# A change to a kernel

A Trainium2 kernel in raw Bass. Each change is traced through the code before it is run; then its result is given, and at the end why.

## The inputs

From the reference program:

~~~python
D_MODEL = 1024
BATCH = 1
SEQ = 512
DEPTH = 1
MIX_WIDTH = D_MODEL
A_HEADS = 4
A_DV = MIX_WIDTH // 2 // A_HEADS
A_DK = A_DV // 2
B_HEADS = 4
B_DV = MIX_WIDTH // 2 // B_HEADS
B_DK = B_DV // 2
A_QK = A_HEADS * A_DK
A_V = A_HEADS * A_DV
B_QK = B_HEADS * B_DK
B_V = B_HEADS * B_DV
GLA_RANK = 16
GLA_GATE_TEMP = 16.0
CONV_W = 3
D_FF = 2816
CHUNK = 64
EPS = 1e-6
IN_WIDTHS = (2 * A_QK, A_V, A_V, 4 * A_HEADS, B_QK, B_QK, B_V, B_V, 2 * GLA_RANK)
IN_COLS = 2 * A_QK + A_V + A_V + 4 * A_HEADS + B_QK + B_QK + B_V + B_V + 2 * GLA_RANK
DEPTH_2 = 2
N_EVEN = (DEPTH_2 + 1) // 2
N_ODD = DEPTH_2 // 2
MEM_LEN = 256
XA_HEADS = 4
XA_HEAD_DIM = D_MODEL // XA_HEADS
POOL_W = D_MODEL // 2
POOL_WINDOWS = (2, 4, 8, 16)
N_POOL_GROUPS = len(POOL_WINDOWS)
POOL_GROUP = POOL_W // N_POOL_GROUPS
CONV_W_2 = D_MODEL // 2
CONV_K = 31
MLA_HEADS = 16
QK_NOPE = 64
QK_ROPE = 32
V_HEAD = 64
Q_LORA = 384
KV_LORA = 256
ROPE_THETA = 10000.0
Q_BLOCK = 128
FFN_CONV_K = 3
NEG = -1e30
def setup_inputs(seed=0):
    out = dict(first_inputs(seed))
    for name, value in second_inputs(seed + 1).items():
        if name != "x":
            out[name + "_2"] = value
    return out
def setup_inputs(seed=0):
    import zlib
    import numpy as np
    out = dict(_drawn_inputs(seed))
    spreads = {}
    factors = {'mlstm_conv_b': 3.42,
     'gla_b': 8.0,
     'ffn_conv_b': 4.706,
     'norm_mix_g_2': 8.0,
     'norm_xa_g_2': 8.0,
     'norm_mem_g_2': 8.0,
     'norm_ffn_g_2': 8.0,
     'ffn_conv_b_2': 8.0,
     'pool_scale_2': 8.0,
     'conv_dw_b_2': 22.59,
     'conv_ln_g_2': 21.65,
     'conv_ln_b_2': 30.372,
     'mla_q_norm_g_2': 8.0,
     'mla_kv_norm_g_2': 8.0,
     'final_norm_g_2': 8.419}
    for name, (base, spread) in spreads.items():
        noise = np.random.default_rng([zlib.crc32(name.encode()), seed]).standard_normal(out[name].shape)
        drawn = base * np.exp(spread * noise) if base else spread * noise
        out[name] = __import__('jax').numpy.asarray(drawn.astype(out[name].dtype))
    for name, factor in factors.items():
        out[name] = (out[name] * factor).astype(out[name].dtype)
    return out
~~~

## The kernel

This version passes the check below. Parts that the changes do not touch are left out, as marked.

~~~python
import numpy as np
import concourse.bass as bass
from concourse import mybir
from contextlib import ExitStack
F32 = mybir.dt.float32
F32R = mybir.dt.float32r
I32 = mybir.dt.int32
ALU = mybir.AluOpType
ACT = mybir.ActivationFunctionType
AX = mybir.AxisListType
P = 128
S = 512
D = 1024
KD = D // P
NB = S // P
MEM = 256
# ... lines 17 to 19 left out
RING = 4
# ... lines 21 to 74 left out
SEQ = []
# ... lines 76 to 95 left out
POS = {_key: _i for _i, _key in enumerate(SEQ)}
MEMORY = [POS[_n, _i] for _n in ("a_o", "b_r") for _i in range(4)]
GATES = len(MEMORY)
# ... lines 99 to 168 left out
TILE0, _at = {}, 0
for _n, _ in TILES:
    if _n not in TILE0:
        TILE0[_n] = _at
        _at += sum(len(_c) for _m, _c in TILES if _m == _n)
BANK, TURN, TILE_DONE = [0] * _at, [0] * _at, [None] * _at
# ... lines 175 to 199 left out
NORMS = ["mix_pre", "ffn_pre", "mem0", "mix2_0", "mem1", "xa0", "ffn2_0", "mix2_1", "xa1", "ffn2_1"]
# ... lines 201 to 210 left out
POSTS = {"post0": ("w_out", (("norm_b", 2), ("w_out", 6))), "post1": ("ff0_d2", (("ff0_d2", 2), ("ff0_d2", 5)))}
def key_tile(i):
    return TILE0["mem_k0a"] + i // 2 if i < 4 else TILE0["mem_k0b"] + i - 4
def program(nc, x_t, mem_t, positions, weights, pool_w, gla_w2, vecs, consts, masks, out):
    ctx = ExitStack()
    with ctx:
# ... lines 217 to 225 left out
        XT = at("XT", [P, KD, S])
        hn_at = place[0]
        hnH = at("hnH", [P, KD, S], F32R)
        hnL = at("hnL", [P, KD, S], F32R)
# ... lines 230 to 233 left out
        MIX = at("MIX", [P, KD, S])
# ... lines 235 to 246 left out
        ssq = at("ssq", [P, S])
        sq = at("sq", [P, 2, S])
# ... lines 249 to 357 left out
        def v(name, i=0):
            return VT[:, VEC[name] + i:VEC[name] + i + 1]
        def c(name, w=P):
            return CT[:, CONST[name]:CONST[name] + w]
        ident, ones, past, future = c("ident"), c("ones"), c("past"), c("future")
# ... lines 363 to 368 left out
        tile_done = sem("tile_done")
# ... lines 370 to 375 left out
        hi_ready, hn_ready = sem("hi_ready"), sem("hn_ready")
# ... lines 377 to 380 left out
        def sig(name):
            if name not in named:
                named[name] = sem(name)
            return named[name]
        def tile_wait(eng, n):
            kind, count = TILE_DONE[n]
            eng.wait_ge(unit_done if kind == "unit" else tile_done, count)
        def gone_wait(eng, n):
            eng.wait_ge(evacuated[BANK[n]], TURN[n] + 1)
        def free(ins, n):
            ins.then_inc(evacuated[BANK[n]], 1)
        def psum(n):
            return bank[BANK[n]]
# ... lines 394 to 397 left out
        def fresh_bank(post, c_):
            name, m = POSTS[post][1][c_ % 2]
# ... lines 400 to 405 left out
                    gone_wait(eng, TILE0[f"s{i // 2}"] + j)
        NORM = {n: i for i, n in enumerate(NORMS)}
        WIDTH = {n: w for n, _, w in UNITS}
        COUNT = {n: k for n, k, _ in UNITS}
        LAST = {n: max(POS[n, i] for i in range(k)) + 1 for n, k, _ in UNITS}
        block = ctx.enter_context(nc.Block())
        runs = []
# ... lines 413 to 419 stand in the diff
        @block.sync
        def _(sp):
            def load(u, slot, w):
                sp.dma_start(raw[:, slot, 0:w], weights[u, :, 0:w]).then_inc(loaded[slot], 16)
            def exchange():
                for i in range(4):
                    gone_wait(sp, TILE0["a_qk"] + i)
# ... lines 427 to 430 left out
            for u0, n, w, kind, ahead in runs:
                i0 = 0
                if u0 == POS["b_qk", 0]:
                    exchange()
                while i0 < n and (u0 + i0 < RING or (n - i0) % RING):
                    if u0 + i0 >= RING:
                        sp.wait_ge(split, u0 + i0 - RING + 1)
                    if u0 + i0 < 3:
                        for c_ in ((0,), (1,), range(2, KD))[u0 + i0]:
                            sp.dma_start(XT[:, c_, :], x_t[c_ * P:c_ * P + P, :]).then_inc(x_in[c_], 16)
                    load(u0 + i0 + ahead, (u0 + i0) % RING, w)
                    if u0 + i0 == 2:
                        sp.dma_start(CT[:, :], consts).then_inc(tables_in, 16)
                        sp.dma_start(W2[:, :, :], gla_w2).then_inc(tables_in, 16)
                    if u0 + i0 == RING - 1:
                        sp.dma_start(MASK[:, :, :], masks).then_inc(sig("level_masks"), 16)
                    i0 += 1
                if i0 < n:
                    with sp.Fori(0, (n - i0) // RING) as i:
                        for j in range(RING):
                            u = u0 + i0 + j
                            sp.wait_ge(split, i * RING + (u - RING + 1))
                            load(i * RING + (u + ahead), u % RING, w)
            sp.wait_ge(out_done, 16 * KD)
        @block.gpsimd
        def _(pool):
# ... lines 457 to 460 left out
            def split_lead():
# ... lines 462 to 470 left out
                for to, at_ in parts:
                    ins = nc.gpsimd.tensor_tensor(lo[:, :, to], src[:, :, at_], hi[:, :, to].bitcast(F32), ALU.subtract)
                ins.then_inc(split, 1)
            def split_unit(u, slot, turn, w):
# ... lines 475 to 477 left out
                pool.wait_ge(hi_split, u - skipped[0] + 1)
                nc.gpsimd.tensor_tensor(wL[:, slot, 0:w], raw[:, slot, 0:w], wH[:, slot, 0:w].bitcast(F32),
                                        ALU.subtract).then_inc(split, 1)
            def probabilities(h):
                for t, b, _, o in SCORE_AT:
                    probs = EM[:, h % 2, b, 0:(b + 1) * P]
                    if o != 2:
# ... lines 485 to 495 stand in the diff
                            slot = (u0 + j) % RING
                            pool.wait_ge(sig("memory_hi"), i * RING + (taken[0] + j + 1))
                            nc.gpsimd.tensor_tensor(wL[:, slot, 0:w], raw[:, slot, 0:w],
                                                    wH[:, slot, 0:w].bitcast(F32), ALU.subtract).then_inc(split, 1)
                    skipped[0] += n
                    taken[0] += n
                    continue
                while i0 < n and (u0 + i0 < RING or (n - i0) % RING):
                    u = u0 + i0
# ... lines 505 to 511 left out
                if i0 < n:
                    with pool.Fori(0, (n - i0) // RING) as i:
                        for j in range(RING):
                            u = u0 + i0 + j
# ... lines 516 to 518 left out
        def _(pe):
            mm = nc.tensor.matmul
            def claim(n):
                if TURN[n] > 0:
                    pe.wait_ge(evacuated[BANK[n]], TURN[n])
            def three(out_, aH, aL, bH, bL, first, last):
                mm(out_, aH, bH, start=first, stop=False)
                mm(out_, aH, bL, start=False, stop=False)
# ... lines 527 to 533 stand in the diff
                    if k == 0:
                        pe.wait_ge(split, u + 1)
                        claim(n)
                    cut = slice(k * P, k * P + P)
                    last = three(psum(n)[:, 0:cols], wH[:, u % RING, cut], wL[:, u % RING, cut],
                                 bH[:, k, :], bL[:, k, :], k == 0, k == kd - 1)
                    if k == kd - 1:
# ... lines 541 to 548 stand in the diff
                            part(i, k)
                    if at_ in after:
                        after[at_]()
            def project_natural(name, aH, aL, kd, blocks, tile0, u0, units, after={}):
                for i in range(units):
                    u = u0 + i
                    pe.wait_ge(split, u + 1)
                    ks = [k for k in (2 * i, 2 * i + 1) if k < kd]
                    for b in range(blocks):
# ... lines 558 to 561 left out
                        for k in ks:
                            cut = slice((k - 2 * i) * S, (k - 2 * i) * S + S)
                            last = three(psum(n)[:, :], aH[:, k, tok], aL[:, k, tok], wH[:, u % RING, cut],
                                         wL[:, u % RING, cut], k == 0, k == kd - 1)
                    last.then_inc(unit_done, 1)
                    if i in after:
                        after[i]()
            def row_sums(n, norm, cols=S):
                pe.wait_ge(sq_used, SQ_END[norm])
                claim(n)
                mm(psum(n)[:, 0:cols], ones, ssq[:, 0:cols], start=True, stop=True).then_inc(tile_done, 1)
            def col_sums(n, norm, blocks=NB):
                pe.wait_ge(sq_used, SQ_END[norm])
                claim(n)
                for b in range(blocks):
                    last = mm(psum(n)[:, b:b + 1], ssq[:, b * P:b * P + P], ones[:, 0:1], start=True, stop=True)
                last.then_inc(tile_done, 1)
            def memory_key(i):
                u, n = POS["mem_k0", i], key_tile(i)
# ... lines 581 to 591 left out
            def feed_forward(f, norm):
                for t, chunks in enumerate(THIRDS):
                    if t == 0:
                        project(f"ff{f}_gu0", hnH, hnL, ready=lambda k: wait_hn(norm, k), lead=3 if f == 0 else 2,
                                after={3 if f == 0 else 1: lambda: row_sums(TILE0[f"row_sum_f{f}"], norm)})
                    else:
                        project(f"ff{f}_gu{t}", hnH, hnL)
                    project(f"ff{f}_d{t}", actH, actL, kd=chunks, lead=2,
                            after={3: lambda: row_sums(TILE0["mem_sums"], "mem", MEM)} if (f, t) == (0, 0) else {},
                            ready=lambda k: gone_wait(pe, TILE0[f"ff{f}_gu{t}"] + 2 * k + 1))
# ... lines 602 to 625 left out
            def gate_columns():
# ... lines 627 to 632 left out
                last.then_inc(tile_done, 1)
            def cumulate():
# ... lines 635 to 644 left out
                last.then_inc(tile_done, 1)
            def gate_rows():
                gone_wait(pe, TILE0["cum"])
                for i, src in enumerate((aN, bN)):
# ... lines 649 to 652 left out
                    last.then_inc(tile_done, 1)
# ... lines 654 to 670 left out
            def score_tiles(h):
# ... lines 672 to 674 left out
                for j in range(0, NB, 2):
# ... lines 676 to 678 left out
                    mm(psum(n)[:, :], qkA[rows, 2 + h // 2, j * P:j * P + P], qkA[rows, h // 2, :], start=True,
                       stop=True).then_inc(tile_done, 1)
                    mm(psum(n + 1)[:, :], qkO[other, h // 2, 1, j * P + P:j * P + 2 * P], qkO[other, h // 2, 0, :],
                       start=True, stop=True).then_inc(tile_done, 1)
            def spread_max(i):
# ... lines 684 to 686 left out
                mm(psum(n)[:, :], ident[0:8, h + 4 * d:h + 4 * d + 1].broadcast_to([8, P]), rowM[:, d, :], start=True,
                   stop=True).then_inc(tile_done, 1)
            def guard_columns():
# ... lines 690 to 695 left out
                last.then_inc(tile_done, 1)
# ... lines 697 to 701 left out
            def value_block(b):
# ... lines 703 to 713 left out
                if b < NB - 1:
                    last.then_inc(tile_done, 1)
            def weigh(i):
                h, d = i // 2, i % 2
                weights_wait(pe, i)
                for g in range(2):
# ... lines 720 to 727 left out
                    last.then_inc(tile_done, 1)
            def log_gate(i):
# ... lines 730 to 732 left out
                mm(psum(n)[:, :], W2[:, i // 2, (i % 2) * P:(i % 2) * P + P], lrT[:, :], start=True, stop=True)\
                    .then_inc(tile_done, 1)
# ... lines 735 to 760 left out
            def turn_head(h):
# ... lines 762 to 766 left out
                last.then_inc(tile_done, 1)
            def head_sum(h):
# ... lines 769 to 771 left out
                mm(psum(n)[:, :], ones, sq[:, h % 2, :], start=True, stop=True).then_inc(tile_done, 1)
            for cc in range(2):
                for lev in range(10):
# ... lines 775 to 779 left out
                    for half in range(2 if lev == 9 else 1):
                        for hh in range(2):
                            claim(tile0 + (2 * hh + half if lev == 9 else hh))
                        for j in ((2 * half, 2 * half + 1) if lev == 9 else range(NB)):
                            for hh in range(2):
                                rows = slice(64 * hh, 64 * hh + 64)
                                n = tile0 + (2 * hh + half if lev == 9 else hh)
                                q_, k_ = (qkB[rows, 0, cc], qkB[rows, 1, cc]) if lev == 0 else \
# ... lines 788 to 794 left out
                                last = mm(to, k_[:, j * P:j * P + P], of, start=True, stop=True)
                                if j == (2 * half + 1 if lev == 9 else NB - 1):
                                    last.then_inc(tile_done, 1)
                    if cc == 1 and lev in (1, 3, 5, 7):
                        turn_head(lev // 2)
                for hh in range(2):
# ... lines 801 to 807 left out
                    for j in range(NB):
                        mm(psum(n)[:, j * P:j * P + P], val[j], Pd[:, hh, j, :], start=(j == 0), stop=False)
                    for j in range(NB):
                        mm(psum(n)[:, (j ^ 1) * P:(j ^ 1) * P + P], val[j], P1[:, hh, j, :], start=False, stop=False)
                    for j in range(NB):
                        to = slice(256, 512) if j < 2 else slice(0, 256)
                        last = mm(psum(n)[:, to], val[j], P2[:, hh, j, :], start=False, stop=(j == NB - 1))
                    last.then_inc(tile_done, 1)
            head_sum(0)
            head_sum(1)
            def mixed_ready(k):
                if k == 2:
                    head_sum(2)
                    head_sum(3)
                gone_wait(pe, TILE0["y_turn"] + k if k < 4 else TILE0["norm_b"] + k - 4)
# ... lines 823 to 831 stand in the diff
            post_sums("post1")
            for i in (1, 2, 3):
                memory_key(i)
            def cross_attention(l):
                norm = f"xa{l}"
                project(f"xq{l}", hnH, hnL, ready=lambda k: wait_hn(norm, k), lead=2,
                        after={1: lambda: row_sums(TILE0[f"row_sum_x{l}"], norm)})
                base = TILE0[f"xatt{l}"]
                def scores(h):
                    for pair in range(2):
# ... lines 842 to 844 left out
                        for q in range(2):
                            tok = slice((2 * pair + q) * P, (2 * pair + q) * P + P)
                            for k in range(2):
                                last = mm(psum(n)[:, q * MEM:q * MEM + MEM], qX[:, 2 * h + k, tok],
                                          KT[l][:, 2 * h + k, :], start=(k == 0), stop=(k == 1))
                        last.then_inc(tile_done, 1)
                def turn(h):
                    for pair in range(2):
# ... lines 853 to 859 left out
                        last.then_inc(tile_done, 1)
                def values(h):
                    gone_wait(pe, xtile(base, "t", h, 1))
                    for f in range(2):
                        n = xtile(base, "o", h, f)
                        claim(n)
                        for m in range(2):
                            last = mm(psum(n)[:, :], VM[l][:, m, h * 256 + f * P:h * 256 + f * P + P],
                                      PX[:, h % 2, m, :], start=(m == 0), stop=(m == 1))
                        last.then_inc(tile_done, 1)
                scores(0)
                for h in range(3):
                    scores(h + 1)
                    turn(h)
                    if h > 0:
                        values(h - 1)
                turn(3)
# ... lines 877 to 883 stand in the diff
                n = TILE0["pool"] + g
                pe.wait_ge(sig("pooled"), g + 1)
                claim(n)
                mm(psum(n)[:, :], pwt[:, g, :], pooled[:, g, :], start=True, stop=True).then_inc(tile_done, 1)
            def memory_values(l, g, after={}):
                project_natural(f"mem_v{l}", memH[l], memL[l], KD, 2, TILE0[f"mem_v{l}"] + 2 * g,
                                POS[f"mem_v{l}", 4 * g], 4, after=after)
            def conv_mean():
# ... lines 892 to 895 left out
                mm(psum(n)[:, :], ones, cvb[:, 1, :], start=True, stop=False)
                mm(psum(n)[:, :], ones, ssq[:, :], start=False, stop=True).then_inc(tile_done, 1)
            def conv_variance():
                n = TILE0["ln_var"]
                claim(n)
                for c_ in range(4):
                    pe.wait_ge(sig("ln_sq"), c_ + 1)
                    last = mm(psum(n)[:, :], ones, cvsq[:, c_, :], start=(c_ == 0), stop=(c_ == 3))
                last.then_inc(tile_done, 1)
# ... lines 905 to 907 left out
            memory_values(0, 1, after={2: lambda: pool_group(0)})
            project("mem_k1", memH[1], memL[1], cols=MEM, ready=lambda k: wait_hn("mem1", k), lead=2,
                    after={1: lambda: pool_group(1), 5: lambda: pool_group(2)})
            memory_values(1, 0, after={1: lambda: pool_group(3)})
            memory_values(1, 1, after={1: conv_mean})
            def out_pairs(pairs, half, ks):
                for k in ks:
# ... lines 915 to 918 left out
                    for i in pairs:
                        u = POS["pc_out", 3 * half + i]
# ... lines 921 to 971 left out
            def latent_sum(name, squares, counts):
# ... lines 973 to 977 left out
                last.then_inc(tile_done, 1)
# ... lines 979 to 992 left out
            last.then_inc(tile_done, 1)
# ... lines 994 to 998 left out
            last.then_inc(tile_done, 1)
            latent_sum("q_sum", [sqQ[:, i, :] for i in range(3)], (3, 4, 5))
            def turn_positions(b):
# ... lines 1002 to 1005 left out
                last.then_inc(tile_done, 1)
# ... lines 1007 to 1023 left out
            for b in range(NB):
# ... lines 1025 to 1034 left out
                if b < NB - 1:
                    last.then_inc(tile_done, 1)
# ... lines 1037 to 1048 left out
            def later_value(b):
# ... lines 1050 to 1057 left out
                last.then_inc(unit_done if b == NB - 1 else tile_done, 1)
            def att_scores(h):
# ... lines 1060 to 1062 left out
                for t, b, c0, o in SCORE_AT:
# ... lines 1064 to 1069 left out
                    if o != 1:
                        last.then_inc(tile_done, 1)
            def att_turn(h):
                for t in range(3):
                    claim(TILE0["turn"] + 3 * h + t)
                for _, b, _, o in SCORE_AT:
                    pe.wait_ge(sig("m_probs"), 4 * h + o + 1)
                    for j in range(b + 1):
# ... lines 1078 to 1081 left out
                        if (b, j) in ((2, 2), (1, 0), (1, 1)):
                            last.then_inc(tile_done, 1)
            def att_values(pair):
# ... lines 1085 to 1095 left out
                last.then_inc(tile_done, 1)
# ... lines 1097 to 1106 left out
            project("mla_o", oH_, oL_, ready=lambda k: gone_wait(pe, TILE0["value"] + k), lead=2)
# ... lines 1108 to 1111 left out
        def _(act):
# ... lines 1113 to 1118 left out
            def square(src, cols=S, dst=None):
# ... lines 1120 to 1123 left out
                run(dst, src, ACT.Square).then_inc(sq_ready, 1)
                nsq[0] += 1
            def high(dst, src, gain):
                run(dst, src, ACT.Copy, scale=gain).then_inc(hi_ready, 1)
            def head_square(h):
                gone_wait(act, TILE0[f"o{h // 2}"] + h % 2)
                run(sq[:, h % 2, :], YB[:, h, :], ACT.Square).then_inc(sig("head_sq"), 1)
# ... lines 1131 to 1133 left out
            def inverse_root(n, dst, tmp, width, cols=S, signal=None, rows=P):
# ... lines 1135 to 1138 left out
                run(dst, tmp, ACT.Exp, scale=-0.5).then_inc(signal, 1)
            def row_root(n, width=D):
                inverse_root(n, rstd[:, :], lnb[:, :], width, signal=rstd_ready)
            def memory_high(i):
                u = MEMORY[i]
                act.wait_ge(loaded[u % RING], 16 * (u // RING + 1))
                act.wait_ge(unit_done, u - RING + 1)
                run(wH[:, u % RING, :], raw[:, u % RING, :], ACT.Copy).then_inc(sig("memory_hi"), 1)
# ... lines 1147 to 1150 left out
            def feed_forward(f):
                base = TILE0[f"row_sum_f{f}"]
                row_root(base)
                for t, chunks in enumerate(THIRDS):
                    for j in range(chunks):
# ... lines 1156 to 1161 left out
                        run(psum(n)[:, :], gpad[:, s_, mid:mid + S], ACT.Identity, bias=v(f"fconv_b{f}", q),
                            scale=v(f"fconv_w{f}", 3 * q + 1)).then_inc(sig("conv_mid"), 1)
# ... lines 1164 to 1168 left out
                        run(actH[:, j, :], psum(n + 1)[:, :], ACT.Copy).then_inc(sig("hid_hi"), 1)
# ... lines 1170 to 1184 left out
            for c_ in range(KD):
                act.wait_ge(x_in[c_], 16)
                high(hnH[:, c_, :], XT[:, c_, :], v("mix_pre", c_))
                if c_ >= 2:
                    act.wait_ge(hn_ready, c_ - 1)
                run(bank[3 + c_ % 2][:, :], XT[:, c_, :], ACT.Copy).then_inc(sig("x_copied"), 1)
# ... lines 1191 to 1194 left out
            def conv_middle(i):
                act.wait_ge(sig("qk_in"), i + 1)
                run(psum(TILE0["a_qk"] + i)[:, :], cpad[:, i % 2, 2:2 + S], ACT.Identity, bias=v("mconv_b", i),
                    scale=v("mconv_w", 3 * i + 1)).then_inc(sig("conv_mid"), 1)
# ... lines 1199 to 1218 left out
            free(run(guardC[:, :, :, :], psum(n)[:, 0:64].rearrange("p (d b h) -> p d b h", d=2, b=NB), ACT.Exp,
                     scale=-1.0), n)
            def first_values():
                act.wait_ge(sig("rcol_ready"), 1)
                for b in range(NB):
                    n = TILE0["a_v"] + b
                    tile_wait(act, n)
                    free(run(VA[:, b, :, 0:P], psum(n)[:, :].rearrange("p (h e) -> p h e", h=4), ACT.Copy,
                             scale=rcol[:, b:b + 1]), n)
# ... lines 1228 to 1265 left out
            def decay_copies(cc):
                for d in range(2):
                    n = TILE0[f"decay{cc}"] + d
                    act.wait_ge(evacuated[BANK[n]], TURN[n])
                    run(psum(n)[:, :], cumF[:, 2 * d + cc, 1 - d:1 - d + S], ACT.Copy).then_inc(sig("decay_in"), 1)
# ... lines 1271 to 1273 left out
            def level_exp(cc, lev):
                dst = arg[:, lev % 2]
                if lev < 8:
                    act.wait_ge(sig("level_arg"), cc * 7 + lev)
                    run(dst, dst, ACT.Exp, scale=1.0 / 16).then_inc(sig("level_exp"), 1)
# ... lines 1279 to 1283 left out
                for d in range(2):
                    n = TILE0[f"decay{cc}"] + d
                    for i, at_ in enumerate(range(0, S, 2 * half)):
                        m = (at_ + half) // P - 1
                        first, second = slice(at_, at_ + half), slice(at_ + half, at_ + 2 * half)
# ... lines 1289 to 1296 left out
            for cc in range(2):
                for lev in range(1, 10):
# ... lines 1299 to 1322 left out
                    if cc == 1 and lev in (3, 5, 7, 9):
                        h = (lev - 3) // 2
                        act.wait_ge(sig("head_out"), h + 1)
                        run(actH[:, h, :], psum(TILE0["y_turn"] + h)[:, :], ACT.Copy).then_inc(sig("y_hi"), 1)
# ... lines 1327 to 1330 left out
                for hh in range(2):
                    n = TILE0[f"lev{cc}_8"] + hh
                    tile_wait(act, n)
                    free(run(P1[:, hh, :, :], psum(n)[:, :], ACT.Copy), n)
                if cc == 0:
                    level_exp(1, 1)
                for q in range(4):
                    n = TILE0[f"lev{cc}_9"] + q
                    tile_wait(act, n)
                    free(run(P2[:, q // 2, 2 * (q % 2):2 * (q % 2) + 2, :], psum(n)[:, :], ACT.Copy), n)
# ... lines 1341 to 1345 left out
                for hh in range(2):
                    n = TILE0[f"o{cc}"] + hh
                    tile_wait(act, n)
                    free(run(YB[:, 2 * cc + hh, :], psum(n)[:, :], ACT.Copy), n)
            def head_root(h):
                n = TILE0["norm_b"] + h
                tile_wait(act, n)
                link(run(psum(n)[:, :], psum(n)[:, :], ACT.Ln, bias=v("eps"), scale=1.0 / P))
                run(psum(n)[:, :], psum(n)[:, :], ACT.Exp, scale=-0.5).then_inc(sig("head_root"), 1)
            def head_high(h):
                act.wait_ge(sig("head_out"), 4 + h + 1)
                run(actH[:, 4 + h, :], psum(TILE0["norm_b"] + h)[:, :], ACT.Copy).then_inc(sig("y_hi"), 1)
            tile_wait(act, TILE0["norm_b"])
            head_square(2)
            act.dma_start(XT[:, :, :], x_t.rearrange("(k p) s -> p k s", p=P)).then_inc(sig("x_back"), 16)
            head_root(0)
            tile_wait(act, TILE0["norm_b"] + 1)
            head_square(3)
            head_root(1)
            head_high(0)
            head_root(2)
            head_high(1)
            head_root(3)
# ... lines 1369 to 1374 stand in the diff
                n, first = TILE0[post], KD * list(POSTS).index(post)
                nc.scalar.preload_act_table_set("natural_log_exp_and_others")
                tile_wait(act, n)
                free(run(psum(n)[:, :], psum(n)[:, :], ACT.Ln, bias=v("eps"), scale=1.0 / D), n)
                gone_wait(act, n)
                run(psum(n)[:, :], psum(n)[:, :], ACT.Exp, scale=-0.5).then_inc(rstd_ready, 1)
                def new_square(c_):
                    act.wait_ge(sig("x_copied_back"), first + c_ + 1)
                    square(XT[:, c_, :], dst=MIX[:, c_, :])
                for c_ in range(KD):
                    act.wait_ge(sig("x_new"), first + c_ + 1)
                    fresh = fresh_bank(post, c_)
                    high(hnH[:, c_, :], fresh, v(next_norm, c_))
                    run(XT[:, c_, :], fresh, ACT.Copy).then_inc(sig("x_copied_back"), 1)
                    if c_ > 0:
                        new_square(c_ - 1)
                new_square(KD - 1)
            for m in range(KD):
                n = TILE0["w_out"] + m
                tile_wait(act, n)
                post_chunk(n, m)
            post_norm("post0", "ffn_pre")
            act.dma_start(memT[:, :, :], mem_t.rearrange("(k p) m -> p k m", p=P)).then_inc(mem_in, 16)
            act.dma_start(posI[:, :], positions).then_inc(mem_in, 16)
# ... lines 1399 to 1409 stand in the diff
                n = TILE0["mem_k1"] + i if l else key_tile(i)
                tile_wait(act, n)
                if l == 0 and i < 4:
                    free(run(KT[0][:, 2 * (i // 2):2 * (i // 2) + 2, :],
                             psum(n)[:, :].rearrange("p (t m) -> p t m", t=2), ACT.Copy), n)
                else:
                    free(run(KT[l][:, i, :], psum(n)[:, 0:MEM], ACT.Copy), n)
            def memory_values(l, half):
                for b in range(2):
                    n = TILE0[f"mem_v{l}"] + 2 * half + b
                    tile_wait(act, n)
                    free(run(VM[l][:, b, half * S:half * S + S], psum(n)[:, :], ACT.Copy), n)
            def pool_take(g):
                n = TILE0["pool"] + g
                tile_wait(act, n)
                run(actH[:, g, :], psum(n)[:, :], ACT.Copy, scale=v("pool_scale", g)).then_inc(sig("pool_hi"), 1)
            def window_input(g):
                gone_wait(act, TILE0["pc_in"] + g)
# ... lines 1428 to 1431 left out
                run(window_bank(g)[:, :], upad[:, g, PADU:], ACT.Copy).then_inc(sig("window_copied"), 1)
            def window_copy(g, i):
                act.wait_ge(sig("windows"), SUM_COUNT[g, i - 1])
                run(win[g % 2][:, PADU:], window_bank(g)[:, :], ACT.Copy).then_inc(sig("window_copied"), 1)
            for i in (0, 2):
                memory_key(0, i)
            for c_ in range(4):
                act.wait_ge(sig("gate_scaled"), c_ + 1)
                n = TILE0["pc_in"] + 8 + c_
                if c_ >= 2:
                    gone_wait(act, TILE0["pc_in"] + 4 + c_ - 2)
# ... lines 1443 to 1445 left out
            for i in range(4, 8):
                memory_high(GATES + i)
            for i in range(28):
# ... lines 1449 to 1456 left out
                if i == 6:
                    act.wait_ge(sig("conv31"), 2 * CONV_K)
                    act.wait_ge(unit_done, LAST["pc_in"])
# ... lines 1460 to 1477 left out
            run(meanb[:, :], psum(n)[:, :], ACT.Copy, scale=1.0 / S).then_inc(sig("mean_copied"), 1)
# ... lines 1479 to 1486 left out
            run(psum(n)[:, :], lnb[:, :], ACT.Exp, scale=-0.5).then_inc(sig("ln_root"), 1)
            run(rstd[:, :], lnb[:, :], ACT.Exp, scale=-0.5).then_inc(rstd_ready, 1)
            run(lncol[:, :], lncol[:, :], ACT.Silu)
            act.wait_ge(unit_done, LAST["mem_v1"])
            for c_ in range(4):
# ... lines 1492 to 1494 left out
                run(actH[:, 4 + c_, :], y, ACT.Copy).then_inc(sig("conv_hi"), 1)
# ... lines 1496 to 1541 left out
            run(sinT[:, :, 0:16], angB[:, :, :], ACT.Sin, scale=-1.0).then_inc(sig("turned"), 1)
# ... lines 1543 to 1551 left out
            def latent_root(i, name, width):
# ... lines 1553 to 1556 left out
                run(psum(n)[:, :], psum(n)[:, :], ACT.Exp, scale=-0.5).then_inc(sig("lora_root"), 1)
            def latent_high(i):
                chunk = (3, 4, 0, 1, 2)[i]
                act.wait_ge(sig("c_normed"), i + 1)
                run(cH[:, chunk, :], psum(TILE0["w_dq"] + chunk)[:, :], ACT.Copy).then_inc(sig("c_hi"), 1)
# ... lines 1562 to 1626 left out
            def att_high(pair):
# ... lines 1628 to 1631 left out
                run(oHL[:, 2 * pair, :], psum(n)[:, :], ACT.Copy).then_inc(sig("m_hi"), 1)
# ... lines 1633 to 1645 left out
            for c_ in range(KD):
                gone_wait(act, TILE0["mla_o"] + c_)
# ... lines 1648 to 1654 left out
            for c_ in range(KD):
                act.wait_ge(sig("final"), c_ + 1)
                act.dma_start(out[c_ * P:c_ * P + P, :], MIX[:, c_, :]).then_inc(out_done, 16)
        @block.vector
        def _(dve):
            step, nsq, nhn, nroot, nconv, posts = [0], [0], [0], [0], [0], [0]
# ... lines 1661 to 1675 left out
            def low(dst, src, gain, hi):
                dve.wait_ge(hi_ready, nhn[0] + 1)
                stt(dst, src, gain, hi.bitcast(F32), ALU.mult, ALU.subtract).then_inc(hn_ready, 1)
# ... lines 1679 to 1703 left out
            def feed_forward(f, next_norm):
# ... lines 1705 to 1709 left out
                for t, chunks in enumerate(THIRDS):
                    for j in range(chunks):
# ... lines 1712 to 1722 left out
                        free(tt(actL[:, j, :], psum(n + 1)[:, :], actH[:, j, :].bitcast(F32), ALU.subtract), n + 1)
                    acc = MIX if f == 0 else XT
                    for m in range(KD):
# ... lines 1726 to 1740 left out
                            memory_low(0, m)
                        if t == 2 and m > 0:
                            norm_chunk(next_norm, m - 1)
                if f == 0:
                    post_squares("ff0_d2", KD - 1)
                else:
                    norm_chunk(next_norm, KD - 1)
# ... lines 1748 to 1753 stand in the diff
                else:
                    free(tt(ssq[:, :], psum(n)[:, :], ssq[:, :], ALU.add), n)
                gone_wait(dve, n)
            def post_norm(post, gain, next_norm):
                first = KD * list(POSTS).index(post)
                root = psum(TILE0[post])[:, :]
                root_wait()
                for name, m in POSTS[post][1]:
# ... lines 1762 to 1772 stand in the diff
                    stt(fresh, fresh, v(gain, c_), XT[:, c_, :], ALU.mult, ALU.add).then_inc(sig("x_new"), 1)
                    if c_ > 0:
                        new_low(c_ - 1)
                new_low(KD - 1)
                for c_ in range(KD):
                    add_squares(c_ == 0, src=MIX[:, c_, :])
            link(nc.vector.memset(ones512[:, :], 1.0))
# ... lines 1780 to 1785 left out
            for c_ in range(KD):
                dve.wait_ge(sig("x_copied"), c_ + 1)
                low(hnL[:, c_, :], bank[3 + c_ % 2][:, :], v("mix_pre", c_), hnH[:, c_, :])
            for c_ in range(KD):
                dve.wait_ge(sq_ready, nsq[0] + 1)
                if c_ == 0:
                    ins = nc.vector.tensor_copy(bank[5][:, :], sq[:, 0, :])
                else:
                    ins = tt(bank[5][:, :] if c_ < KD - 1 else ssq[:, :], bank[5][:, :], sq[:, c_ % 2, :], ALU.add)
# ... lines 1795 to 1838 left out
            def weights(i):
                h, d = i // 2, i % 2
                gone_wait(dve, TILE0[f"max{i}"])
                for j in range(NB):
                    n = TILE0[f"s{h}"] + j
                    tile_wait(dve, n)
                    cols = slice(j * P, S) if d == 0 else slice(0, j * P + P)
# ... lines 1846 to 1873 left out
            def log_gate(i):
                dve.wait_ge(sig("softplus_a"), i + 1)
                stt(zc[:, :], zb[:, :], 0.0, zc[:, :], ALU.min, ALU.subtract).then_inc(sig("log_a_made"), 1)
# ... lines 1877 to 1879 left out
            def level_arg(cc, lev):
# ... lines 1881 to 1892 left out
                after = halves(psum(n)[:, :] if in_psum else fw[:, 1:1 + S])
                before = halves(psum(n + 1)[:, :] if in_psum else bw[:, 0:S])
                q_, k_ = halves(arg[:, s_, 0, :]), halves(arg[:, s_, 1, :])
# ... lines 1896 to 1901 left out
                tt(k_[:, :, 1, :], before[:, :, 1, :], bmid, ALU.subtract).then_inc(sig("level_arg"), 1)
# ... lines 1903 to 1997 left out
            def glu_value(c_):
# ... lines 1999 to 2001 left out
                gone_wait(dve, TILE0["pc_in"] + 8 + c_)
# ... lines 2003 to 2013 left out
            def window_mean(g):
# ... lines 2015 to 2020 left out
                tt(pooled[:, g, 0:16], to[:, 0:16], upad[:, g, PADU:PADU + 16], ALU.subtract).then_inc(sig("pooled"), 1)
# ... lines 2022 to 2051 left out
            dve.wait_ge(unit_done, LAST["pc_in"])
# ... lines 2053 to 2066 left out
            tt(ssq[:, :], psum(TILE0["conv"] + 3)[:, :], ssq[:, :], ALU.add).then_inc(sig("ln_sum"), 1)
# ... lines 2068 to 2175 left out
            def rotate(dst, n, temp, cos, sin, signal):
# ... lines 2177 to 2185 left out
                tt(dst, to, ssq[:, 0:heads * 32].rearrange("p (h c) -> p h c", c=32), ALU.add).then_inc(signal, 1)
# ... lines 2187 to 2221 left out
            scale = (64 + 32) ** -0.5
# ... lines 2223 to 2237 left out
            def att_inverse(h):
                for t, cols in enumerate((slice(0, 1), slice(1, 3), slice(3, 4))):
                    gone_wait(dve, TILE0["score"] + 3 * h + t)
                    nc.vector.reciprocal(mst[:, h % 2, 8 + cols.start:8 + cols.stop],
                                         mst[:, h % 2, 4 + cols.start:4 + cols.stop]).then_inc(sig("m_inverse"), 1)
# ... lines 2243 to 2325 left out
def lay_vectors(a):
    cols = {
# ... lines 2328 to 2387 left out
    program(nc, out=out, **args)
    result = run_bass_kernel_spmd(nc, [arrays], core_ids=[0])
    return np.ascontiguousarray(result.results[0]["out"].T).reshape(1, S, D)
~~~

## The check

Each version is built for the chip and then run in the instruction-level simulator with its race detector on. The run must end, and the outputs must be finite and agree with the reference within bounds. A version can fail by a data race, a semaphore race, a deadlock, NaN or inf, wrong values, a read of memory that it has not written, or a refusal by the build. The simulator fills memory that was never written with NaN and refuses most reads of bytes that still belong to an earlier tile.

## Change 1, to the kernel above

~~~diff
--- before.py
+++ after.py
@@ -413,7 +413,7 @@
         for u, (n, i) in enumerate(SEQ):
             w, ahead = WIDTH[n], UNIT0[n] + i - u
             kind = "memory" if u in MEMORY else ""
-            if runs and runs[-1][2:] == [w, kind, ahead] and u != POS["mla_o", 2]:
+            if runs and runs[-1][2:] == [w, kind, ahead] and u not in (POS["mla_o", 2], POS["ff0_gu0", RING]):
                 runs[-1][1] += 1
             else:
                 runs.append([u, 1, w, kind, ahead])
@@ -485,11 +485,20 @@
                         pool.wait_ge(sig("m_inverse"), 3 * h + t + 1)
                     nc.gpsimd.tensor_tensor(probs, probs, mst[:, h % 2, 8 + o:9 + o].broadcast_to([P, (b + 1) * P]),
                                             ALU.mult).then_inc(sig("m_probs"), 1)
+            def odd_low(c_):
+                pool.wait_ge(hi_ready, KD * NORM["ffn_pre"] + c_ + 1)
+                pool.wait_ge(sig("x_copied_back"), c_ + 1)
+                pool.wait_ge(hn_ready, KD * NORM["ffn_pre"] + c_)
+                nc.gpsimd.scalar_tensor_tensor(hnL[:, c_, :], XT[:, c_, :], v("ffn_pre", c_), hnH[:, c_, :].bitcast(F32),
+                                               ALU.mult, ALU.subtract).then_inc(hn_ready, 1)
             for u0, n, w, kind, _ in runs:
                 i0 = 0
                 if u0 == POS["mla_o", 2]:
                     for h in range(MLA_HEADS):
                         probabilities(h)
+                if u0 == POS["ff0_gu0", RING]:
+                    for c_ in range(1, KD, 2):
+                        odd_low(c_)
                 if kind == "memory":
                     with pool.Fori(0, n // RING) as i:
                         for j in range(RING):
@@ -527,7 +536,7 @@
                 return mm(out_, aL, bH, start=False, stop=last)
             def wait_hn(norm, k):
                 pe.wait_ge(hn_ready, KD * NORM[norm] + k + 1)
-            def project(name, bH, bL, kd=KD, cols=S, ready=None, after={}, lead=0, order=None):
+            def project(name, bH, bL, kd=KD, cols=S, ready=None, after={}, lead=0, order=None, late=0):
                 order = range(COUNT[name]) if order is None else order
                 def part(i, k):
                     u, n = POS[name, i], TILE0[name] + i
@@ -541,8 +550,11 @@
                         last.then_inc(unit_done, 1)
                 for k in range(kd if lead else 0):
                     ready(k)
-                    for i in order[:lead]:
+                    for i in order[:lead - 1 if k < late else lead]:
                         part(i, k)
+                    if k == late - 1:
+                        for k_ in range(late):
+                            part(order[lead - 1], k_)
                 for at_, i in enumerate(order):
                     if at_ >= lead:
                         for k in range(kd):
@@ -823,9 +835,11 @@
             project("w_out", actH, actL, ready=mixed_ready, lead=3)
             def post_sums(post):
                 n = TILE0[post]
-                gone_wait(pe, TILE0[POSTS[post][0]] + KD - 1)
+                gone_wait(pe, TILE0[POSTS[post][0]] + KD - 2)
                 claim(n)
-                mm(psum(n)[:, :], ones, ssq[:, :], start=True, stop=True).then_inc(tile_done, 1)
+                mm(psum(n)[:, :], ones, ssq[:, :], start=True, stop=False)
+                pe.wait_ge(sig("post_sq"), KD * (list(POSTS).index(post) + 1))
+                mm(psum(n)[:, :], ones, sq[:, 0, :], start=False, stop=True).then_inc(tile_done, 1)
             post_sums("post0")
             feed_forward(0, "ffn_pre")
             memory_key(0)
@@ -877,7 +891,7 @@
                 values(2)
                 values(3)
                 project(f"xo{l}", actH, actL, ready=lambda k: gone_wait(pe, xtile(base, "o", k // 2, k % 2)), lead=2)
-            project("pc_in", hnH, hnL, ready=lambda k: wait_hn("mix2_0", k), lead=3,
+            project("pc_in", hnH, hnL, ready=lambda k: wait_hn("mix2_0", k), lead=3, late=3,
                     order=[4, 8, 5, 9, 6, 10, 7, 11, 0, 1, 2, 3],
                     after={3: lambda: row_sums(TILE0["row_sum3"], "mix2_0")})
             def pool_group(g):
@@ -1369,6 +1383,10 @@
             head_high(2)
             head_high(3)
             def post_chunk(n, m):
+                if m == KD - 1:
+                    run(sq[:, 0, :], psum(n)[:, :], ACT.Square).then_inc(sig("post_sq"), 1)
+                    free(run(MIX[:, m, :], psum(n)[:, :], ACT.Copy), n)
+                    return
                 run(MIX[:, m, :], psum(n)[:, :], ACT.Copy).then_inc(sig("post_copied"), 1)
                 run(psum(n)[:, :], psum(n)[:, :], ACT.Square).then_inc(sig("post_sq"), 1)
             def post_norm(post, next_norm):
@@ -1399,11 +1417,10 @@
             act.dma_start(pwt[:, :, :], pool_w.rearrange("g c d -> c g d")).then_inc(mem_in, 16)
             feed_forward(0)
             for m in range(KD):
-                if 4 <= m < 7:
+                if m >= 4:
                     memory_high(GATES + m - 4)
                 act.wait_ge(sig("post_sum"), m + 1)
                 post_chunk(TILE0["ff0_d2"] + m, m)
-            memory_high(GATES + 3)
             post_norm("post1", "mix2_0")
             row_root(TILE0["row_sum3"])
             def memory_key(l, i):
@@ -1748,6 +1765,8 @@
             def post_squares(name, m):
                 n = TILE0[name] + m
                 posts[0] += 1
+                if m == KD - 1:
+                    return
                 dve.wait_ge(sig("post_sq"), posts[0])
                 if m == 0:
                     free(nc.vector.tensor_copy(ssq[:, :], psum(n)[:, :]), n)
@@ -1762,11 +1781,18 @@
                     gone_wait(dve, TILE0[name] + m)
                 def new_low(c_):
                     dve.wait_ge(sig("x_copied_back"), first + c_ + 1)
+                    if post == "post0" and c_ % 2:
+                        nhn[0] += 1
+                        return
+                    dve.wait_ge(hn_ready, nhn[0])
                     low(hnL[:, c_, :], fresh_bank(post, c_), v(next_norm, c_), hnH[:, c_, :])
                 for c_ in range(KD):
                     fresh = fresh_bank(post, c_)
-                    dve.wait_ge(sig("post_copied"), first + c_ + 1)
-                    if c_ > 1:
+                    if c_ < KD - 1:
+                        dve.wait_ge(sig("post_copied"), (KD - 1) * (first // KD) + c_ + 1)
+                    else:
+                        gone_wait(dve, TILE0[POSTS[post][0]] + c_)
+                    if c_ > 1 and not (post == "post0" and c_ % 2):
                         dve.wait_ge(hn_ready, nhn[0])
                     tt(fresh, MIX[:, c_, :], root, ALU.mult).then_inc(sig("post_scaled"), 1)
                     dve.wait_ge(sig("post_scaled"), first + c_ + 1)
~~~

### Trace

1. Hunks in order.
- `runs`: a new run starts at `POS["ff0_gu0", RING]`, for both `sync` and `gpsimd`.
- Pool: `odd_low(c_)` for c_ = 1, 3, 5, 7. It reads `XT`, `hnH` and `VT`, writes `hnL` and increments `hn_ready`.
- `project`: new `late`, default 0.
- `post_sums`: waits for tile KD-2, then runs two matmuls, from `ssq` and from `sq[:, 0, :]`, with a wait on `post_sq` between them.
- `pc_in`: `late=3`.
- ACT `post_chunk`: m = 7 squares into `sq[:, 0, :]`, copies to `MIX` and frees the bank.
- ACT: `memory_high(GATES + 3)` moves ahead of the last chunk.
- DVE `post_squares`: m = 7 only counts.
- DVE `post_norm`: skips odd lows for post0; the waits on `hn_ready` and `post_copied` change.

2. Run split. D_FF = 2816 is 22 chunks of 128 columns, so `ff0_gu0` should have more than 4 gate/up units and the key exists (the table is left out). The run entry keeps u0, w, kind and ahead. Slots are `(u0 + i0) % RING` or `u % RING`, and the loop step is 4 units, so slots keep their values wherever a run starts. The leading `while` peels `(n - i0) % RING` units in both engines. The waits use absolute counts `i * RING + (u - RING + 1)`. Nothing shifts.

3. Can Pool reach `odd_low` when DVE needs it? Before it, Pool splits `ff0_gu0` 0..3. Their slots need the units four earlier, at latest the last `w_out` units, which PE finishes before post0's root exists. The body of `split_unit` is left out in part. It waits on `hi_split` at `u - skipped[0] + 1`; the incrementing line is not printed. If DVE made those highs inside `post_norm` a cycle would be possible, but no printed line of `post_norm` does so. After `odd_low(7)` Pool proceeds to unit 4, which PE needs only once its lead loop over three units has ended. No cycle is printed.

4. Counts on `hn_ready` in post0, NORM["ffn_pre"] = 1. It starts at 8.
- c_ = 0: DVE has nhn = 8, passes `wait_ge(hn_ready, 8)` and raises it to 9.
- c_ = 1: Pool waits for 9 and raises it to 10; DVE only sets nhn to 10.
- c_ = 2: DVE waits for 10 and raises it to 11.
- c_ = 6: DVE waits for 14 and raises it to 15.
- c_ = 7: Pool waits for 15 and raises it to 16.
The two engines alternate strictly, so PE's `8 + k + 1` can be met by only one increment. (This assumes the unprinted tail of `low` advances nhn, which its own wait `nhn[0] + 1` requires.) Next come DVE's `memory_low` increments inside `feed_forward`. They follow tiles that PE could finish only after `wait_hn(norm, 7)`, so they are behind Pool's sixteenth.

5. Data of `odd_low`. Does `XT[:, c_, :]` hold the new value? ACT writes it from `fresh` with `x_copied_back`, and Pool waits `c_ + 1`. `hnH` is covered by `hi_ready` at 8 + c_ + 1. `v("ffn_pre", c_)` was already used as scale by the ACT instruction whose increment Pool awaits. ACT's `new_square` only reads `XT`; its write goes to `MIX`. XT's next printed writers are much later, in post1. All operands are SBUF, so the rule that GPSIMD has no PSUM access (the Trainium skill, PSUM page) is kept; reading XT instead of `fresh_bank` is what makes that so. The scalar is a [P,1] column. The Trainium skill does not list `scalar_tensor_tensor` for GPSIMD by name, and leaves a small doubt. Pool partitions match in inputs and output, and the previous Pool results are not read.

6. Reuse of the fresh banks in post0. At c_ = 3, DVE skips the `hn_ready` wait before `tt(fresh, ...)`. Who reads that bank from c_ = 1? ACT's `high` and `Copy`. DVE called `new_low(1)` in iteration 2, and its wait for `x_copied_back` 2 stands ahead of the early return. Both ACT reads precede that increment. Pool never reads the bank. At c_ = 4, nhn is 11, which covers DVE's own low of c_ = 2, the bank's reader. At c_ = 7, `new_low(5)` awaited 6. Both parities close. A later PE claim of a fresh bank behind hn 16 is still safe: Pool's last increment comes after `x_copied_back` 8.

7. Is x_copied_back a deadlock risk? DVE at even c_ waits for Pool's c_-1, which waits for ACT's copy of c_-1, which waits for `x_new` c_, issued earlier by DVE. ACT's loop never waits on `hn_ready` there. It progresses.

8. post0 sums. ACT m = 0..6 raises `post_sq` to 7; m = 7 raises it to 8. DVE uses posts 1..7, counts 8 silently and takes 9..15 for post1. PE waits for 8 and 16. `ssq` is complete after m = 6, whose `tt(ssq...)` carries the free that `gone_wait(... KD - 2)` awaits. The first matmul has start=True, stop=False; the second start=False, stop=True, with no other matmul between, only the wait on `post_sq`. By the PSUM page, the first clears and sets the bits of the bank and the second adds. The sum therefore holds all 8 squares. DVE next writes `ssq` in `add_squares`, after `root_wait`, which lies behind both matmuls.

9. `sq[:, 0, :]` ownership. In post0 the earlier reader is `head_sum(2)`; PE issued it in `mixed_ready(2)`, before the last `w_out` matmul, and matmuls complete in program order (TensorE page). ACT has that tile before m = 7. In post1 the earlier squares belong to norms whose `row_sums` waited for `SQ_END`, including `mem_sums` in `ff0_d0`, all before `ff0_d2`. `new_square` writes to MIX, so `sq` is not overwritten before the root. Closed for the named tensor; placement aliases are left out.

10. Bank of m = 7. One free formerly came from DVE; DVE now returns early and ACT's Copy gives one. The Square read precedes the Copy on a FIFO engine. PE may claim after that increment. DVE reads `MIX[:, 7, :]` after `gone_wait` on `+ 7`. `post_copied` is now 7 per post: DVE waits 1..7, then 7 * 1 + 1 = 8..14. Consistent. For post1, `post_sum` 8 precedes ACT's overwrite of MIX[7], so the accumulator read is done.

11. `memory_high(GATES + 3)` before chunk 7. It needs `unit_done >= u - RING + 1`. MEMORY's tail is left out. Could it need a unit that PE does after `post_sums`? GATES + 2 already stands before chunk 6. If the four units directly follow `ff0_d2`, GATES + 3 needs ff0_d2's last unit, finished before `post_sums`. If they begin one later, it needs `memory_key(0)`, also ahead of `post_sums`. Starting two later would deadlock only now, since GATES + 2 would then need only `memory_key(0)`. No printed line suggests such a start, but this remains the unseen spot.

12. `late=3`. For k = 0, 1, 2 units 4 and 8 run; after k = 2, unit 5 runs k_ = 0, 1, 2; from k = 3 all three run. Each unit sees k = 0..7 once, with start at 0. Unit 5's split wait and claim occur at its k_ = 0, later than before. `unit_done` still comes in order at k = 7. With late = 0, `k < 0` and `k == -1` never hold, so other calls are unchanged.

13. Weighing. No fault is met. The riskiest new access is Pool writing the odd `hnL` chunks from `XT` while sharing `hn_ready` with DVE; `pool.wait_ge(sig("x_copied_back"), c_ + 1)` closes the data and the paired `hn_ready` waits close the count. Remaining doubt is in the left-out MEMORY positions, buffer placement and the GPSIMD instruction form. The forecast is a pass.

Verdict before the run: it passes the check (chance of passing: 84 in 100).

### Result

The version was refused by the build.

~~~text
ValueError: I-969: Engine Pool is invalid for TensorScalarPtr instruction. Must be DVE. A scalar_tensor_tensor runs only on the Vector engine (DVE), and the compiler refuses the program. Use nc.vector.scalar_tensor_tensor
  line 2414, in kernel: program(nc, out=out, **args)
  line 455, in program: @block.gpsimd
  line 501, in _: odd_low(c_)
  line 492, in odd_low: nc.gpsimd.scalar_tensor_tensor(hnL[:, c_, :], XT[:, c_, :], v("ffn_pre", c_), hnH[:, c_, :].bitcast(F32),
~~~

## Trying a fix

The build refuses `nc.gpsimd.scalar_tensor_tensor` in `odd_low`: I-969 says that Pool cannot take its TensorScalarPtr form and that only DVE can. Change 1 added this call, the only such Pool call printed; step 5 had left its form as a small doubt. Going back to DVE would undo the move of the odd lows. Pool already runs `tensor_tensor`, with a [P,1] column broadcast in `probabilities`, so a multiply and a subtract can replace the call. The product needs F32 storage: `hnL` is F32R and could round it. `sq[:, 1, :]` is F32; `head_sum(3)` precedes post0, and ACT's next printed phase, `feed_forward(0)`, starts with `row_root`, behind all sixteen `hn_ready` counts. A Pool semaphore must order the two instructions.

~~~diff
--- before.py
+++ after.py
@@ -490,6 +490,9 @@
                 pool.wait_ge(sig("x_copied_back"), c_ + 1)
                 pool.wait_ge(hn_ready, KD * NORM["ffn_pre"] + c_)
-                nc.gpsimd.scalar_tensor_tensor(hnL[:, c_, :], XT[:, c_, :], v("ffn_pre", c_), hnH[:, c_, :].bitcast(F32),
-                                               ALU.mult, ALU.subtract).then_inc(hn_ready, 1)
+                nc.gpsimd.tensor_tensor(sq[:, 1, :], XT[:, c_, :], v("ffn_pre", c_).broadcast_to([P, S]),
+                                        ALU.mult).then_inc(sig("odd_product"), 1)
+                pool.wait_ge(sig("odd_product"), c_ // 2 + 1)
+                nc.gpsimd.tensor_tensor(hnL[:, c_, :], sq[:, 1, :], hnH[:, c_, :].bitcast(F32),
+                                        ALU.subtract).then_inc(hn_ready, 1)
             for u0, n, w, kind, _ in runs:
                 i0 = 0
~~~

Both replacements use a Pool instruction already present in the passing kernel. The product counts are 1 to 4, and each later multiply waits for the earlier subtract through `hn_ready`, so `sq[:, 1, :]` is not overwritten early. The sum is likely unchanged, since the product stays F32. New risks are one more semaphore and an unseen alias of `sq`; the left-out `MEMORY` positions could also hide a second fault. A pass is more likely than not. Chance of passing: 77 in 100.

The patched version passed the check.

The run confirms that the build takes both Pool `tensor_tensor` calls and that the simulator, with its race detector, accepts the `odd_product` counts and the use of `sq[:, 1, :]`; the patched version was not run on a chip. The patch cures the fault for the check and keeps the odd lows on Pool. It gives up the single fused instruction: each odd chunk now takes two, with a wait between them, and half of `sq` as scratch.

## Why change 1 failed

The rule that decides the case comes from the message: `scalar_tensor_tensor` runs only on the Vector engine, so its place inside `@block.gpsimd` is refused while the program is being built, before any count, wait or bank matters.

On a chip. The build refuses this version, so no program exists and nothing reaches a chip.

The trace in hindsight. Step 5 went wrong. It left `scalar_tensor_tensor` on GPSIMD as "a small doubt" and let the access stand after checking only memory, shape and waits. That the instruction exists on Pool was assumed.

The printed code gave a warning, though not proof: the printed Pool arithmetic in the passing kernel is all `nc.gpsimd.tensor_tensor`, while the fused multiply and subtract of `low` is an `stt` in the `@block.vector` part.

Step 13 was false in its "No fault is met" and in its forecast of a pass. It ranked Pool's write of the odd `hnL` chunks, with the shared `hn_ready`, as the riskiest access and listed the instruction form last among the remaining doubts, although the form is tested first, at build. Step 11 rightly left the start of the four units that `memory_high(GATES)` to `memory_high(GATES + 3)` take open as "the unseen spot". The patched version keeps the moved `memory_high(GATES + 3)` and passed in the simulator, so the deadlock imagined there did not occur.

To carry over. When a change moves a fused operation such as `scalar_tensor_tensor` from the Vector engine to Pool, settle first whether Pool accepts that instruction at all, before tracing memory, waits and counts. Here it does not, while a two-input `tensor_tensor` multiply or subtract is accepted.
